# Retuning of the PEER down phase (three-pass products for all but the last four expert tiles, low halves shared between VectorE and GpSimd, a new schedule of row pairs) together with a reworked retention normalisation

A Trainium2 kernel in raw Bass, reviewed for correctness before it was run.

## The reference

~~~python
import jax, jax.numpy as jnp
from jax import lax
import numpy as np
D_MODEL = 1024
BATCH = 1
SEQ = 512
DEPTH = 1
DEC_BATCH = 8
DEC_SEQ = 16
PAST_LEN = 128
CHUNK = 64
D_CONV = D_MODEL
CONV_W = 3
RET_HEADS = 4
RET_DK = D_MODEL // RET_HEADS
RET_DV = D_MODEL // RET_HEADS
D_RET_V = RET_HEADS * RET_DV
D_MIX = D_MODEL
ROPE_BASE = 10000.0
PEER_HEADS = 8
N_KEYS = 128
N_EXPERTS = N_KEYS * N_KEYS
PEER_TOPK = 16
D_KEY = 256
D_HALF = D_KEY // 2
PEER_BLOCK = 128
EPS = 1e-6
IN_SPLITS = (D_CONV, D_CONV, D_CONV, RET_HEADS * RET_DK, RET_HEADS * RET_DK, D_RET_V, D_RET_V, D_MIX, D_MIX)
D_IN = 3 * D_CONV + 2 * RET_HEADS * RET_DK + 2 * D_RET_V + 2 * D_MIX
kernel_name = 'hybrid_conv_retention_peer_stream_step'
def _rmsnorm(x, g):
    xf = x.astype(jnp.float32)
    y = xf * lax.rsqrt(jnp.mean(xf * xf, axis=-1, keepdims=True) + EPS)
    return (y * g.astype(jnp.float32)).astype(x.dtype)
def _ret_log_decay():
    return jnp.log1p(-jnp.exp2(-5.0 - jnp.arange(RET_HEADS, dtype=jnp.float32)))
def _rope(x, pos):
    half = x.shape[-1] // 2
    inv = ROPE_BASE ** (-jnp.arange(half, dtype=jnp.float32) / half)
    ang = pos.astype(jnp.float32)[:, None] * inv[None, :]
    cos = jnp.cos(ang)[None, :, None, :]
    sin = jnp.sin(ang)[None, :, None, :]
    x1 = x[..., :half].astype(jnp.float32)
    x2 = x[..., half:].astype(jnp.float32)
    return jnp.concatenate([x1 * cos - x2 * sin, x1 * sin + x2 * cos], axis=-1)
def _ret_chunk(S, qkv):
    q, k, v = qkv
    L = q.shape[2]
    lg = _ret_log_decay()
    n = jnp.arange(L, dtype=jnp.float32)
    diff = n[:, None] - n[None, :]
    decay = jnp.where(diff >= 0, jnp.exp(lg[:, None, None] * jnp.maximum(diff, 0.0)), 0.0)
    att = jnp.einsum('bhld,bhmd->bhlm', q, k) * decay
    o = (jnp.einsum('bhlm,bhme->bhle', att, v)
         + jnp.einsum('bhld,bhde->bhle', q, S) * jnp.exp(lg[:, None] * (n + 1.0))[:, :, None])
    kw = k * jnp.exp(lg[:, None] * (L - 1.0 - n))[:, :, None]
    S_new = jnp.exp(lg * L)[:, None, None] * S + jnp.einsum('bhmd,bhme->bhde', kw, v)
    return S_new, o
def _retention(q, k, v, S0):
    b, h, L, _ = q.shape
    if L <= CHUNK:
        return _ret_chunk(S0, (q, k, v))
    nc = L // CHUNK
    def split(t):
        return jnp.moveaxis(t.reshape(b, h, nc, CHUNK, t.shape[-1]), 2, 0)
    S, o = lax.scan(_ret_chunk, S0, (split(q), split(k), split(v)))
    o = jnp.moveaxis(o, 0, 2).reshape(b, h, L, v.shape[-1])
    return S, o
def _mixer(h, conv_state, ret_state, pos, w_in, conv_w, w_out):
    b, l, _ = h.shape
    pts = np.cumsum(IN_SPLITS)[:-1].tolist()
    cb, cc, ch, q, k, v, rg, ga, gb = jnp.split(h @ w_in, pts, axis=-1)
    u = cc * ch
    ext = jnp.concatenate([conv_state.astype(u.dtype), u], axis=1)
    conv = ext[:, 0:l] * conv_w[0] + ext[:, 1:l + 1] * conv_w[1] + ext[:, 2:l + 2] * conv_w[2]
    y_conv = cb * conv
    new_conv = ext[:, -(CONV_W - 1):]
    qh = jnp.transpose(_rope(q.reshape(b, l, RET_HEADS, RET_DK), pos), (0, 2, 1, 3))
    kh = jnp.transpose(_rope(k.reshape(b, l, RET_HEADS, RET_DK), pos) * (RET_DK ** -0.5), (0, 2, 1, 3))
    vh = jnp.transpose(v.reshape(b, l, RET_HEADS, RET_DV).astype(jnp.float32), (0, 2, 1, 3))
    S, o = _retention(qh, kh, vh, ret_state.astype(jnp.float32))
    o = o * lax.rsqrt(jnp.mean(o * o, axis=-1, keepdims=True) + EPS)
    o = jnp.transpose(o, (0, 2, 1, 3)).reshape(b, l, D_RET_V).astype(h.dtype)
    y_ret = jax.nn.silu(rg) * o
    m = jax.nn.sigmoid(ga) * y_conv + jax.nn.sigmoid(gb) * y_ret
    return m @ w_out, new_conv, S.astype(ret_state.dtype)
def _peer(h, w_q, sub_keys, u_tab, v_tab):
    b, l, d = h.shape
    T = b * l
    pad = (-T) % PEER_BLOCK
    blocks = jnp.pad(h.reshape(T, d), ((0, pad), (0, 0))).reshape(-1, PEER_BLOCK, d)
    sk = sub_keys.astype(jnp.float32)
    def blk(hb):
        q = (hb @ w_q).reshape(PEER_BLOCK, PEER_HEADS, 2, D_HALF).astype(jnp.float32)
        s = jnp.einsum('thpd,pkd->thpk', q, sk)
        sv, si = lax.top_k(s, PEER_TOPK)
        cand = (sv[:, :, 0, :, None] + sv[:, :, 1, None, :]).reshape(PEER_BLOCK, PEER_HEADS, PEER_TOPK * PEER_TOPK)
        cidx = (si[:, :, 0, :, None] * N_KEYS + si[:, :, 1, None, :]).reshape(PEER_BLOCK, PEER_HEADS, PEER_TOPK * PEER_TOPK)
        ts, tp = lax.top_k(cand, PEER_TOPK)
        e = jnp.take_along_axis(cidx, tp, axis=-1)
        g = jax.nn.softmax(ts, axis=-1)
        a = jax.nn.gelu(jnp.einsum('thkd,td->thk', u_tab[e], hb).astype(jnp.float32), approximate=False)
        return jnp.einsum('thk,thkd->td', (g * a).astype(hb.dtype), v_tab[e])
    out = lax.map(blk, blocks).reshape(-1, d)[:T]
    return out.reshape(b, l, d)
def _layer(x, conv_state, ret_state, pos, norm1, w_in, conv_w, w_out, norm2, wq, sk, u_tab, v_tab):
    m, cs, rs = _mixer(_rmsnorm(x, norm1), conv_state, ret_state, pos, w_in, conv_w, w_out)
    x = x + m
    x = x + _peer(_rmsnorm(x, norm2), wq, sk, u_tab, v_tab)
    return x, cs, rs
def setup_inputs(seed: int = 0) -> dict:
    key = jax.random.key(seed)
    ks = jax.random.split(key, 15)
    nrm = jax.random.normal
    f32 = jnp.float32
    return {
        'x_prompt': nrm(ks[0], (BATCH, SEQ, D_MODEL), f32),
        'x_sample': nrm(ks[1], (DEC_BATCH, DEC_SEQ, D_MODEL), f32),
        'state_conv': nrm(ks[2], (DEPTH, DEC_BATCH, CONV_W - 1, D_CONV), f32),
        'state_ret': nrm(ks[3], (DEPTH, DEC_BATCH, RET_HEADS, RET_DK, RET_DV), f32) * RET_DK ** -0.5,
        'norm1_g': 1.0 + 0.02 * nrm(ks[4], (DEPTH, D_MODEL), f32),
        'w_in': nrm(ks[5], (DEPTH, D_MODEL, D_IN), f32) * D_MODEL ** -0.5,
        'conv_w': nrm(ks[6], (DEPTH, CONV_W, D_CONV), f32) * CONV_W ** -0.5,
        'w_out': nrm(ks[7], (DEPTH, D_MIX, D_MODEL), f32) * D_MIX ** -0.5,
        'norm2_g': 1.0 + 0.02 * nrm(ks[8], (DEPTH, D_MODEL), f32),
        'peer_wq': nrm(ks[9], (DEPTH, D_MODEL, PEER_HEADS * D_KEY), f32) * D_MODEL ** -0.5,
        'peer_subkeys': nrm(ks[10], (DEPTH, 2, N_KEYS, D_HALF), f32) * D_HALF ** -0.5,
        'peer_u': nrm(ks[11], (DEPTH, N_EXPERTS, D_MODEL), f32) * D_MODEL ** -0.5,
        'peer_v': nrm(ks[12], (DEPTH, N_EXPERTS, D_MODEL), f32) * PEER_HEADS ** -0.5,
        'final_g': 1.0 + 0.02 * nrm(ks[13], (D_MODEL,), f32),
    }
def reference(x_prompt, x_sample, state_conv, state_ret, norm1_g, w_in, conv_w, w_out, norm2_g,
              peer_wq, peer_subkeys, peer_u, peer_v, final_g):
    bp, lp, _ = x_prompt.shape
    ls = x_sample.shape[1]
    pos_p = jnp.arange(lp)
    pos_s = PAST_LEN + jnp.arange(ls)
    zero_conv = jnp.zeros((bp, CONV_W - 1, D_CONV), x_prompt.dtype)
    zero_ret = jnp.zeros((bp, RET_HEADS, RET_DK, RET_DV), x_prompt.dtype)
    xp, xs = x_prompt, x_sample
    cp_l, rp_l, cs_l, rs_l = [], [], [], []
    for i in range(DEPTH):
        ws = (norm1_g[i], w_in[i], conv_w[i], w_out[i], norm2_g[i], peer_wq[i], peer_subkeys[i], peer_u[i], peer_v[i])
        xp, cp, rp = _layer(xp, zero_conv, zero_ret, pos_p, *ws)
        xs, cs, rs = _layer(xs, state_conv[i], state_ret[i], pos_s, *ws)
        cp_l.append(cp)
        rp_l.append(rp)
        cs_l.append(cs)
        rs_l.append(rs)
    y_prompt = _rmsnorm(xp, final_g)
    y_sample = _rmsnorm(xs, final_g)
    new_conv_prompt = jnp.stack(cp_l)
    new_ret_prompt = jnp.stack(rp_l)
    new_conv_sample = jnp.stack(cs_l)
    new_ret_sample = jnp.stack(rs_l)
    return (y_prompt, y_sample, new_conv_prompt, new_ret_prompt, new_conv_sample, new_ret_sample)
_drawn_inputs = setup_inputs
def setup_inputs(seed=0):
    import zlib
    import numpy as np
    out = dict(_drawn_inputs(seed))
    spreads = {}
    factors = {}
    for name, (base, spread) in spreads.items():
        noise = np.random.default_rng([zlib.crc32(name.encode()), seed]).standard_normal(out[name].shape)
        drawn = base * np.exp(spread * noise) if base else spread * noise
        out[name] = __import__('jax').numpy.asarray(drawn.astype(out[name].dtype))
    for name, factor in factors.items():
        out[name] = (out[name] * factor).astype(out[name].dtype)
    return out
~~~

## The kernel before

This version passed the check below.

Parts that the change does not touch are left out, as marked.

~~~python
import math
from contextlib import ExitStack
import numpy as np
import concourse.bass as bass
from concourse import mybir
from concourse.alu_op_type import AluOpType as ALU
F32 = mybir.dt.float32
F32R = mybir.dt.float32r
BF16 = mybir.dt.bfloat16
U32 = mybir.dt.uint32
ACT = mybir.ActivationFunctionType
AX = mybir.AxisListType
ds = bass.ds
P = 128
D = 1024
KT = D // P
PROMPT, STREAMS, STEP = 512, 8, 16
T = PROMPT + STREAMS * STEP
TT = T // P
PT = PROMPT // P
HALF = T // 2
PAST = 128
CONV_W = 3
HEADS, DK, DV = 4, 256, 256
PH, NKEY, TOPK = 8, 128, 16
FULL, SHORT = 4, 4
SUMS = FULL * TOPK + (TOPK - FULL) * SHORT
SKIP = FULL * (TOPK - SHORT)
SIDES = 2 * PH
KW = 6
GROUP = 4
NE_GROUPS = NKEY // GROUP
EPS = 1e-6
SPLITS = {n: i * KT for i, n in enumerate(("cb", "cc", "ch", "q", "k", "v", "rg", "ga", "gb"))}
A_MIX = 9 * KT
N_WOUT = KT
A_WQ = SIDES
UB = 2 + PROMPT + STREAMS * (STEP + 2)
CW = UB - 2
BLK = 8
GT = 32
LOWEST = -3.0e38
NS = 2
ND = TT - NS
SD = NS * P
TD = T - SD
NB = TD // GT
ROWS = NS * P
QUERY_TOKENS = (slice(0, P), slice(P, SD), slice(SD, T))
PAIR = 2
NPAIR = ROWS // PAIR
SLOTS = 14
UP_BANKS = 2
BESIDE = 2
AHEAD = 2
LINES = 4
EXP_FIRST = -13
EXP_AT = {1: 7, 2: 36, 3: 64, 4: 93}
SCORES_AT = {2: 6, 3: 45, 4: 73}
PICKT_AT = {2: 41, 3: 69, 4: 98}
GATE_AT = 99
GATE_ENDS = GATE_AT + TD // (2 * BLK)
INSIDE = 9
RETRIEVAL_AT = -7.6
DOWN_RING = 2 * GROUP
HALVES = 4
GAP = 11
CYCLE = INSIDE + GAP
HOTS = 4
EARLY = 4
TURN_FIRST = (4, 2, 3, 2, 2, 2, 2, 1)
TURN_IN = (2, 0, 2, 3, 4, 1, 3, 3)
PER_HEAD = sum(TURN_IN)
PER_CONV = 6
TURNED_GB = 2 + PER_HEAD
TURNED_CONV = HEADS * PER_HEAD + TURNED_GB
N_CONV = (NKEY - TURNED_CONV) // PER_CONV
def pair_at(b):
    if b >= NPAIR_R:
        return GATE_AT + 2 + 4 * (b - NPAIR_R)
    turn, i = b // CYCLE, b % CYCLE
    e = RETRIEVAL_AT + 28.6 * turn + (0.5 + 2.0 * i if i < INSIDE else 17.3 + 0.97 * (i - INSIDE))
    return math.floor(e)
NPAIR_R = 4 * INSIDE + 3 * GAP
NPAIR_U = NPAIR_R + 6
def three(e):
    return e < NKEY - GROUP and e % 5 in (0, 2, 4)
THREES = [e for e in range(NKEY) if three(e)]
SPLIT = {e: n for n, e in enumerate(THREES)}
def pair_after(b):
    return next(e for e in range(NKEY) if b < NPAIR_U + (NPAIR - NPAIR_U) * (e + 1) // NKEY)
def rows_order():
    order = [("u", r) for r in range(AHEAD * PAIR)]
    for r in range(ROWS):
        if r + AHEAD * PAIR < ROWS:
            order.append(("u", r + AHEAD * PAIR))
        order.append(("v", r))
    return order
ORDER = rows_order()
PLACE = {item: n for n, item in enumerate(ORDER)}
def w_in_order():
    order = []
    for h in range(HEADS):
        for name in ("q", "k", "v", "rg"):
            order += [SPLITS[name] + 2 * h, SPLITS[name] + 2 * h + 1]
# ... lines 106 to 109 left out
def tables():
    f = np.float32
    half = DK // 2
    pos = np.concatenate([np.arange(PROMPT), np.tile(PAST + np.arange(STEP), STREAMS)]).astype(f)
# ... lines 114 to 154 left out
def build_program(nc, io):
    ctx = ExitStack()
    with ctx:
        v_rows = io["peer_v"].rearrange("e p d -> (e p) d")
        u_rows = nc.dram_tensor("u_rows", [NKEY * P, D], F32).ap()
# ... lines 160 to 170 left out
        def sem(name):
            return ctx.enter_context(nc.semaphore(name))
# ... lines 173 to 290 left out
        ps = ctx.enter_context(nc.psum_tensor("ps", [P, 8, 512], F32))
        gates = nc.dram_tensor("gates", [NE_GROUPS, P, NB, GROUP * GT], F32).ap()
        acts = nc.dram_tensor("acts", [NKEY, P, TD], F32).ap()
# ... lines 294 to 345 left out
        pick_ready = sem("pick_ready")
        pickT_done = sem("pickT_done")
        pickT_used = sem("pickT_used")
        onehot_ready = sem("onehot_ready")
        onehot_used = sem("onehot_used")
        gt_ready = sem("gt_ready")
        gt_stored = [sem(f"gt_stored{i}") for i in range(2)]
        g_loaded = [sem(f"g_loaded{v}") for v in range(2)]
        al_loaded = [sem(f"al_loaded{v}") for v in range(2)]
        a_stored = [sem(f"a_stored{i}") for i in range(2)]
        p_ready = sem("p_ready")
        sums_done = sem("down_sums_done")
        v_loaded = [sem(f"down_tile_loaded{i}") for i in range(DOWN_RING)]
        v_high = sem("v_high_done")
        v_split = sem("v_low_done")
        p_high = sem("p_high_done")
        p_split = sem("p_low_done")
        rows_ready = sem("row_numbers_ready")
        u_loaded = [sem(f"u_tile_loaded{i}") for i in range(2)]
        turned = sem("u_tile_turned")
        u_stored = [sem(f"u_rows_stored{i}") for i in range(3)]
        gelu_done = sem("row_gelu_only_done")
        hrow_done = sem("h_rows_done")
        hrow_ready = sem("h_rows_ready")
        row_in = [sem(f"row_loaded{i}") for i in range(SLOTS)]
        dot_one = sem("row_dot_done")
        act_done = sem("row_gelu_done")
        row_done = sem("row_added")
        y_ready = sem("y_ready")
        y_stored = [sem(f"y_stored{i}") for i in range(2)]
        fin_loaded = sem("fin_loaded")
        N_W0 = A_MIX
        N_WQ = N_W0 + N_WOUT
        A_U = A_MIX + 3 * A_WQ
        A_V = A_U + NKEY
        block = ctx.enter_context(nc.Block())
        def down_tile(e):
            i = e % DOWN_RING
            return raw[:, i, :] if i < GROUP else v_more[i - GROUP][:, :]
# ... lines 385 to 387 left out
        def _(sp):
# ... lines 389 to 429 left out
            STATES = {4: range(3), 5: range(3, 6), 6: range(6, 9)}
            def head_in(h, first, states=True):
                for t in range(8):
                    tile_in(t % GROUP, tile_of(io["w_in"], h * 8 + t), h * 2 + t // GROUP)
# ... lines 434 to 476 left out
            def plain_in(i, src):
                if i < GROUP:
                    sp.wait_ge(lo_ready, N_WQ + i - 3)
                else:
                    sp.wait_ge(a_used, A_MIX + i - 3)
                sp.dma_start(raw[:, i % GROUP, :], src).then_inc(loaded[i % GROUP], 16)
            def acts_out(e):
# ... lines 484 to 494 left out
                if g == 0:
                    for i in range(2):
                        sp.wait_ge(gt_stored[i], 16 * (NB // 2))
                for i in range(2):
                    sp.wait_ge(a_stored[i], 16 * (GROUP // 2) * (g + 1))
                src = gates[g, :, :, :]
                sp.dma_start(gr[:, g % 2, :, :, :].rearrange("p b k t -> p b (k t)"), src).then_inc(g_loaded[g % 2], 16)
                src = acts[g * GROUP:(g + 1) * GROUP, :, :].rearrange("k p t -> p k t")
                sp.dma_start(al[:, g % 2, :, :], src).then_inc(al_loaded[g % 2], 16)
            def down_in(e):
                if e < GROUP:
                    sp.wait_ge(a_used, A_V + e - 3)
                elif e < DOWN_RING:
                    sp.wait_ge(a_used, A_V)
                elif three(e - DOWN_RING):
                    sp.wait_ge(v_split, SPLIT[e - DOWN_RING] + 1)
                else:
                    sp.wait_ge(a_used, A_V + e - DOWN_RING + 1)
                sp.dma_start(down_tile(e), io["peer_v"][e, :, :]).then_inc(v_loaded[e % DOWN_RING], 16)
            for u in range(GROUP):
                down_in(u)
                acts_out(NKEY - GROUP + u)
                if u == 0:
                    group_in(0)
            group_in(1)
            for u in range(GROUP):
                down_in(GROUP + u)
            for g in range(1, NE_GROUPS):
                if g + 1 < NE_GROUPS:
                    group_in(g + 1)
                    for u in range(GROUP):
                        down_in((g + 1) * GROUP + u)
            sp.wait_ge(a_used, A_V + NKEY - GROUP)
            sp.wait_ge(row_done, ROWS)
            sp.dma_start(fin_g[:, :], io["final_g"]).then_inc(fin_loaded, 16)
# ... lines 530 to 535 left out
        def _(pool):
            def low(dst, u, n):
                pool.wait_ge(hi_ready, n + 1)
                hi, lo = dst
                nc.gpsimd.tensor_tensor(lo[u][:, :], raw[:, u, :], hi[u][:, :].bitcast(F32),
                                        ALU.subtract).then_inc(lo_ready, 1)
            def rows_low(which, tt, hf_):
                for b in range(2):
                    pool.wait_ge(h_split, which * 2 * TT + 2 * tt + b + 1)
                    f = hf_[:, b, :].rearrange("p (k t) -> p k t", k=4)
                    hs = (slice(None), slice(4 * b, 4 * b + 4), slice(tt * P, (tt + 1) * P))
                    nc.gpsimd.tensor_tensor(h_lo[hs], f, h_hi[hs].bitcast(F32), ALU.subtract).then_inc(h_ready, 1)
            A, B = (wa_hi, wa_lo), (wb_hi, wb_lo)
            for tt in range(TT):
                if tt == TT - 2:
                    low(A, 0, 0)
                rows_low(0, tt, hf)
            for u in range(1, GROUP):
                low(A, u, u)
            with pool.Fori(1, A_MIX // GROUP) as i:
                for u in range(GROUP):
                    low(A, u, i * GROUP + u)
            for u in range(GROUP):
                low(B, u, N_W0 + u)
            for u in range(GROUP):
                low(A, u, N_W0 + GROUP + u)
            for n, (kind, r_) in enumerate(ORDER):
                if kind == "u" and r_ % P == 0:
                    pool.wait_ge(rows_ready, r_ // P + 1)
                if n == 0:
                    for i in range(3):
                        pool.wait_ge(u_stored[i], 64 * ((NKEY + 2 - i) // 3))
                    pool.wait_ge(a_used, A_MIX + 1)
                if n >= SLOTS:
                    had, r_had = ORDER[n - SLOTS]
                    pool.wait_ge(dot_one if had == "u" else row_done, r_had + 1)
                nc.gpsimd.indirect_dma_start(
                    slots[n % SLOTS][:, :], None, u_rows if kind == "u" else v_rows,
                    bass.IndirectOffsetOnAxis(ap=row_id[:, r_ // P, r_ % P:r_ % P + 1], axis=0),
                ).then_inc(row_in[n % SLOTS], 16)
        @block.scalar
        def _(act):
            def high_a(u, n, a, ring_free=True):
                act.wait_ge(loaded[u], (n - u) * (16 // GROUP) + 16)
                if ring_free:
                    act.wait_ge(a_used, a - 3)
                nc.scalar.activation(wa_hi[u][:, :], raw[:, u, :], ACT.Copy).then_inc(hi_ready, 1)
            def high_b(u, n):
                act.wait_ge(loaded[u], (n - u) * (16 // GROUP) + 16)
                nc.scalar.activation(wb_hi[u][:, :], raw[:, u, :], ACT.Copy).then_inc(hi_ready, 1)
            def tile_psum(par):
                return ps[:, 2 * par:2 * par + 2, 0:HALF]
            def two(t):
                return t.rearrange("p (a b) -> p a b", a=2)
            def out_of_psum(dst, par, func, a):
                act.wait_ge(a_used, a + 1)
                nc.scalar.activation(two(dst), tile_psum(par), func).then_inc(evac, 1)
            def norm_row(which, tt):
# ... lines 594 to 639 left out
            def retention_end(g):
                act.wait_ge(st_ready, g * 9 + 9)
                act.wait_ge(ms_done, g + 1)
                nc.scalar.activation(two(sq[0]), ps[:, 5:8:2, 0:HALF], ACT.Sqrt, bias=eps[:, 0:1]).then_inc(orms_ready, 1)
            def head_tile(h, t, first=False, second=False):
                if first and t < 2:
# ... lines 646 to 683 left out
            def conv_tile(ct, u, first=False):
                if u in (0, 2) and not first:
                    act.wait_ge(cc_used if u == 0 else c_used, ct)
                out_of_psum(c_in[:, u, :], u % 2, ACT.Sigmoid if u == 3 else ACT.Copy, ct * GROUP + (HEADS * 8 + KT + u))
            def conv_tiles(ct, first=False):
# ... lines 689 to 728 left out
            def query_out(i, tok):
                act.wait_ge(a_used, A_MIX + i + 1)
                nc.scalar.activation(qpT[:, i % SIDES, tok], ps[:, 2 + i % UP_BANKS, 0:tok.stop - tok.start],
                                     ACT.Copy).then_inc(evac, 1)
            def up_evac(e):
                act.wait_ge(a_used, A_U + e + 1)
                if e >= 2:
                    act.wait_ge(a_stored[e % 2], 16 * (e // 2))
# ... lines 737 to 740 left out
            def pair_gelu(b):
# ... lines 742 to 744 left out
                if b >= LINES:
                    act.wait_ge(row_done, PAIR * (b - LINES + 1))
                for i in range(PAIR):
                    r_ = b * PAIR + i
# ... lines 749 to 751 left out
            def gate_out(n):
# ... lines 753 to 756 left out
                if n % 8 == 0 and blk_ >= 2:
                    act.wait_ge(gt_stored[blk_ % 2], 16 * (blk_ // 2))
                act.wait_ge(onehot_used, n + 1)
                src = ps[:, 4 + n % 4, :].rearrange("p (t k) -> p k t", t=4)
                at_ = (n % 8) * 4
                nc.scalar.activation(gts[blk_ % 2][:, :, at_:at_ + 4], src, ACT.Copy).then_inc(gt_ready, 1)
                if n % 8 == 7:
                    act.wait_ge(gt_ready, n + 1)
                    act.dma_start(gates[:, :, blk_, :].rearrange("g p f -> p g f"),
                                  gts[blk_ % 2][:, :, :].rearrange("p (g k) t -> p g (k t)", k=GROUP)).then_inc(gt_stored[blk_ % 2], 16)
            pair_next = 0
            for e in range(-3 * A_WQ, NKEY):
# ... lines 769 to 783 left out
            def down_high(e):
                n = SPLIT[e]
                if n == 0:
                    for blk_ in range(2):
                        act.wait_ge(gt_stored[blk_], 16 * (NB // 2))
                if n >= HALVES:
                    act.wait_ge(a_used, A_V + THREES[n - HALVES] + 1)
                act.wait_ge(v_loaded[e % DOWN_RING], 16 * (e // DOWN_RING + 1))
                nc.scalar.activation(v_hi[n % HALVES][:, :], down_tile(e), ACT.Copy).then_inc(v_high, 1)
                act.wait_ge(p_ready, e + 1)
                nc.scalar.activation(p_hi[:, e % GROUP, :], p32[:, e % GROUP, :], ACT.Copy).then_inc(p_high, 1)
# ... lines 795 to 810 left out
        def _(dve):
            line = Line(dve, dve_chain)
            def then(ins, s, value):
                ins.then_inc(s, 1)
                dve.wait_ge(s, value)
            nc.vector.memset(eps[:, :], EPS).then_inc(eps_ready, 1)
            def row_factor(which, tt, n=1):
                dve.wait_ge(rms_ready, which * TT + tt + n)
# ... lines 819 to 823 left out
                line.then(nc.vector.tensor_scalar(t_, t_, -0.5, 1.5, ALU.mult, ALU.add))
                nc.vector.tensor_tensor(r_, r_, t_, ALU.mult).then_inc(factor_ready, n)
                dve.wait_ge(factor_ready, which * TT + tt + n)
            def split_rows(which, tt, hf_, gain):
# ... lines 828 to 891 left out
            def prompt_state(g, first):
                dve.wait_ge(st_done, g * 9 + 1)
                if not first:
                    dve.wait_ge(sp_stored, g * 16)
                then(nc.vector.tensor_copy(sp_new[:, :], ps[:, 6, :]), st_ready, g * 9 + 1)
                for s in range(KW - PT, KW):
                    stream_keys(g, s)
            def stream_state(g, s):
                dve.wait_ge(st_done, g * 9 + (s + 2))
                row = s_in[:, s, :, :].rearrange("p a b -> p (a b)")
                then(nc.vector.scalar_tensor_tensor(row, row, g16[:, ds(g, 1)], ps[:, [6, 4][(s + 1) % 2], :],
                                                    ALU.mult, ALU.add), st_ready, g * 9 + (s + 2))
                if s + KW < STREAMS:
                    stream_keys(g, s + KW)
            def outputs(g, between):
                dve.wait_ge(orms_ready, g + 1)
                r_, v_ = sq[1], sq[0]
                rr, vv = (t.rearrange("p (a b) -> p a b", a=2) for t in (r_, v_))
                line.then(nc.vector.reciprocal(r_, v_))
                line.then(nc.vector.tensor_tensor(v_, r_, r_, ALU.mult))
                then(nc.vector.scalar_tensor_tensor(vv, ps[:, 5:8:2, 0:HALF], EPS, vv, ALU.add, ALU.mult),
                     ms_used, g + 1)
                between()
                line.then(nc.vector.tensor_scalar(v_, v_, -0.5, 1.5, ALU.mult, ALU.add))
                line.then(nc.vector.tensor_tensor(r_, r_, v_, ALU.mult))
                for et in range(2):
                    yr = yret[:, ds(g * 2 + et, 1), :].rearrange("p o t -> p (o t)")
                    line.then(nc.vector.tensor_tensor(o_sb[:, et, :], o_sb[:, et, :], r_, ALU.mult))
                    then(nc.vector.tensor_tensor(yr, yr, o_sb[:, et, :], ALU.mult), yret_ready, g * 2 + (et + 1))
            def gb_times(t):
                dve.wait_ge(evac, HEADS * 8 + t + 1)
                nc.vector.tensor_tensor(yret[:, t, :], yret[:, t, :], qk_raw[:, t % GROUP, :],
                                        ALU.mult).then_inc(gate_used, 1)
            dve.wait_ge(ret_consts, 16 * 6)
            turn(0, 6)
            rotate_q(0)
            turn(6, 2)
# ... lines 929 to 931 left out
                g = h - 1
                scores(g, h)
                rotate_q(h)
                turn(2, 2, h, PER_HEAD)
                rotate_k(h)
                prompt_state(g, first)
                stream_state(g, 0)
                done = 4
                for s in range(1, STREAMS):
                    stream_state(g, s)
                    n = 2 if s in (3, 5, 7) else 1
                    turn(done, n, h, PER_HEAD)
                    done += n
                outputs(g, lambda: turn(14, 2, h, PER_HEAD))
                turn(16, 2, h, PER_HEAD)
            R_PER = 2 * 5 + 1 + 3 + 2
            line.turn(0, R_PER)
            head_round(1, True)
            line.close(1)
            with dve.Fori(2, HEADS) as h:
                line.turn(h - 2, R_PER)
                head_round(h, False)
            line.close(HEADS - 2)
            scores(HEADS - 1, HEADS)
            n_gb = HEADS * PER_HEAD
            gb_times(0)
            turn(n_gb + 2, 1)
            gb_times(1)
            turn(n_gb + 3, 1)
            gb_times(2)
            turn(n_gb + 4, 1)
# ... lines 963 to 985 left out
            C_PER = 1 + 1 + 3 + 1 + 3 + 1
# ... lines 987 to 989 left out
            def conv_round(ct, turning):
# ... lines 991 to 1015 left out
                line.then(nc.vector.tensor_tensor(y[:, :], y[:, :], ga, ALU.mult))
                nc.vector.tensor_tensor(y[:, :], y[:, :], yret[:, ds(ct, 1), :].rearrange("p o t -> p (o t)"), ALU.add).then_inc(c_used, 1)
                dve.wait_ge(c_used, ct + 1)
                if turning:
# ... lines 1020 to 1022 left out
                line.then(nc.vector.tensor_scalar(mh, y[:, :], 1.0, None, ALU.mult))
                nc.vector.tensor_tensor(ml, y[:, :], mh.bitcast(F32), ALU.subtract).then_inc(m_ready, 1)
                dve.wait_ge(m_ready, ct + 1)
                if turning:
# ... lines 1027 to 1035 left out
            def add_products(stage, odd, between=()):
                between = list(between)
                for n in range(10):
# ... lines 1039 to 1042 left out
                    sl = x[:, tt, dh * 512:(dh + 1) * 512]
                    nc.vector.tensor_tensor(sl, sl, ps[:, acc_bank(n, odd), :], ALU.add).then_inc(acc_added, 1)
                    if n % 2 and n < 2 * len(between):
                        between[n // 2]()
# ... lines 1047 to 1064 left out
            def top_sixteen(rows, less, values, places, between):
# ... lines 1066 to 1084 left out
                line.then(last)
            def retrieval(tt, between=lambda: None):
                dve.wait_ge(s_done, tt + 1)
                sc = [ps[:, 4 + s // 4, (s % 4) * NKEY:(s % 4 + 1) * NKEY] for s in range(SIDES)]
# ... lines 1089 to 1103 left out
                nc.vector.tensor_tensor(ts[:, :, :], ts[:, :, :], mx[:, 0, :].unsqueeze(2).broadcast_to([P, PH, TOPK]),
                                        ALU.subtract).then_inc(ts_ready, 1)
                tpf = tp[:, :, :].rearrange("p h k -> p (h k)")
                line.mark(nc.vector.tensor_scalar(tij[:, 0, :], tpf, 4, None, ALU.logical_shift_right))
# ... lines 1108 to 1139 left out
                nc.vector.scalar_tensor_tensor(row_id[:, tt, :], pick[:, 0, :], float(NKEY), pick[:, 1, :],
                                               ALU.mult, ALU.add).then_inc(rows_ready, 1)
                dve.wait_ge(rows_ready, tt + 1)
            def picks_out(tt):
# ... lines 1144 to 1150 left out
            acc = ps[:, 0:2, :].rearrange("p a b -> p (a b)")
            def dot(r_):
                n = PLACE["u", r_]
                dve.wait_ge(row_in[n % SLOTS], 16 * (n // SLOTS + 1))
                up_row = slots[n % SLOTS][:, :]
                nc.vector.tensor_tensor_reduce(up_row, up_row, h_row[:, r_ // P, :], 1.0, 0.0, ALU.mult, ALU.add,
                                               dots[:, r_ // PAIR % LINES, r_ % PAIR:r_ % PAIR + 1]).then_inc(dot_one, 1)
            def pair_step(b):
                for i in range(PAIR):
# ... lines 1160 to 1164 left out
                    n = PLACE["v", r_]
                    dve.wait_ge(row_in[n % SLOTS], 16 * (n // SLOTS + 1))
                    down_row = slots[n % SLOTS][:, :]
                    had = x[:, r_ // P, :] if r_ % P == 0 else acc
                    out = x[:, r_ // P, :] if r_ % P == P - 1 else acc
                    if r_:
                        dve.wait_ge(row_done, r_)
                    nc.vector.scalar_tensor_tensor(out, down_row, row_w[:, b % LINES, i:i + 1], had,
                                                   ALU.mult, ALU.add).then_inc(row_done, 1)
            def onehots(blk_):
                par = blk_ % HOTS
                if blk_ >= HOTS:
                    dve.wait_ge(onehot_used, 2 * (blk_ - HOTS + 1))
                if blk_:
                    dve.wait_ge(onehot_ready, blk_)
                tok = slice(blk_ * BLK, (blk_ + 1) * BLK)
                def each(t):
# ... lines 1182 to 1189 left out
            def weigh(e):
# ... lines 1191 to 1194 left out
                if e >= GROUP:
                    dve.wait_ge(a_used, A_V + e - 3)
                p_, a_ = (t.rearrange("p (b t) -> p b t", t=GT) for t in (p32[:, u, :], al[:, g % 2, u, :]))
                nc.vector.tensor_tensor(p_, a_, gr[:, g % 2, :, u, :], ALU.mult).then_inc(p_ready, 1)
            def low_of_tile(e):
                n = SPLIT[e]
                dve.wait_ge(v_high, n + 1)
                if n >= HALVES:
                    dve.wait_ge(a_used, A_V + THREES[n - HALVES] + 1)
                nc.vector.tensor_tensor(v_lo[n % HALVES][:, :], down_tile(e), v_hi[n % HALVES][:, :].bitcast(F32),
                                        ALU.subtract).then_inc(v_split, 1)
            def low_of_gated(e):
                dve.wait_ge(p_high, SPLIT[e] + 1)
                u = e % GROUP
                nc.vector.tensor_tensor(p_lo[:, u, :], p32[:, u, :], p_hi[:, u, :].bitcast(F32),
                                        ALU.subtract).then_inc(p_split, 1)
            taken = [0]
            def next_pair():
                pair_step(taken[0])
                taken[0] += 1
            retrieval(0)
            for r_ in range(AHEAD * PAIR):
                dot(r_)
            for tt in range(1, TT):
                retrieval(tt, next_pair)
                for i in range(GAP if tt < TT - 1 else 0):
                    next_pair()
                    if i == 1 and tt >= NS:
                        picks_out(tt)
            assert taken[0] == NPAIR_R
            picks_out(TT - 1)
            for blk_ in range(TD // BLK):
                onehots(blk_)
                if blk_ % 8 == 6:
                    next_pair()
            b = taken[0]
            for e in range(NKEY):
                weigh(e)
                if three(e):
                    low_of_tile(e)
                    low_of_gated(e)
                while b < NPAIR and pair_after(b) == e:
                    pair_step(b)
                    b += 1
            def final_sums(i):
                dve.wait_ge(sums_done, i + 1)
                for dh in range(2):
                    sl = x[:, NS + i, dh * 512:(dh + 1) * 512]
                    nc.vector.tensor_tensor(sl, sl, ps[:, 2 + 2 * i + dh, :], ALU.add).then_inc(acc_added, 1)
            def final_rows(tt):
                if tt >= 1:
                    row_factor(2, tt - 1)
                    if tt == 1:
                        dve.wait_ge(fin_loaded, 16)
                    if tt >= 3:
# ... lines 1250 to 1257 left out
        def _(pe):
            def product(u, par, n, a, wait_evac=True, rows_from=None, between=lambda: None):
                pe.wait_ge(lo_ready, n + 1)
                if wait_evac:
                    pe.wait_ge(evac, a - 1)
                for hv in range(2):
                    out = ps[:, 2 * par + hv, 0:HALF]
                    tok = slice(hv * HALF, (hv + 1) * HALF)
                    if rows_from is not None:
                        pe.wait_ge(h_split, rows_from + 2 * TT - 1 + hv)
                        pe.wait_ge(h_ready, rows_from + 2 * -(-(hv + 1) * HALF // P))
                    for k in range(KT):
                        cols = slice(k * P, (k + 1) * P)
# ... lines 1271 to 1273 left out
                    if hv == 0:
                        between()
                last.then_inc(a_used, 1)
            def by_token(lhs, rhs, stage, odd, ready, first=False, between=()):
                between = list(between)
                parts = list(enumerate(zip(lhs, rhs)))
                e_ = len(parts) - 1
                def add(n, i, pair):
                    tt, dh = n // 2, n % 2
                    out = ps[:, acc_bank(n, odd), :]
# ... lines 1284 to 1302 left out
            def turn_rows(which, tt, xs_):
                pe.wait_ge(xs_ready, which * TT + tt + 1)
                for b in range(2):
                    if tt:
                        pe.wait_ge(h_ready if which else h_split, which * 2 * TT + 2 * (tt - 1) + b + 1)
                    for k in range(4):
                        cols = slice((4 * b + k) * P, (4 * b + k + 1) * P)
# ... lines 1310 to 1312 left out
            for tt in range(TT):
                turn_rows(0, tt, xs)
            def head_tile(h, t, first=False, between=lambda: None):
                product(t % GROUP, t % 2, h * 8 + t, h * 8 + t, not (first and t < 2), 0 if first and t == 0 else None,
                        between)
# ... lines 1318 to 1335 left out
                pe.wait_ge(kw_ready, g * 12 + (PT + s + 1))
                if s >= 1:
                    pe.wait_ge(st_ready, g * 9 + s)
                bank = [6, 4][(s + 1) % 2]
                for d in range(2):
                    last = nc.tensor.matmul(ps[:, bank, d * DV:(d + 1) * DV], kw[:, (PT + s) % KW, d * P:(d + 1) * P],
                                            kv[:, PT, DK:DK + DV], start=True, stop=True)
                last.then_inc(st_done, 1)
            def retention_step(g, t, first=False):
                if t == 0:
                    pe.wait_ge(qk_ready, g * 2 + 2)
                    pe.wait_ge(evac, g * 8 + 6)
                    if not first:
                        pe.wait_ge(st_ready, g * 9)
                        pe.wait_ge(ms_used, g)
                    for tt in range(4):
                        turn_kv(tt)
                if t == 1:
                    pe.wait_ge(kv_ready, g * TT + 1)
                    turn_kv(4)
                    for j in range(3):
                        pe.wait_ge(kv_ready, g * TT + (j + 2))
                        score(j)
                if t == 2:
                    pe.wait_ge(kv_ready, g * TT + 5)
                    score(3)
                    pe.wait_ge(att_ready, g * 5 + 1)
                    score(4)
                if t == 3:
                    pe.wait_ge(att_ready, g * 5 + 5)
                    for et in range(2):
# ... lines 1367 to 1386 left out
                if t == 7:
                    pe.wait_ge(sq_ready, g * 2 + 2)
                    for hv in range(2):
                        for et in range(2):
                            last = nc.tensor.matmul(ps[:, 5 + 2 * hv, 0:HALF], ones[:, :],
                                                    sq[et][:, hv * HALF:(hv + 1) * HALF], start=(et == 0), stop=(et == 1))
                    last.then_inc(ms_done, 1)
            def streams_inside(g, t):
                for s in {5: (2,), 6: (4,), 7: (6, 7)}.get(t, ()):
# ... lines 1396 to 1425 left out
            def query(i, tok):
# ... lines 1427 to 1429 left out
                for k in range(KT):
                    last = nc.tensor.matmul(ps[:, 2 + i % UP_BANKS, 0:tok.stop - tok.start], w[:, k * P:(k + 1) * P],
                                            h2[:, k, tok], start=(k == 0), stop=(k == KT - 1))
                last.then_inc(a_used, 1)
            pe.wait_ge(h_ready, 2 * TT + 2)
            for i in range(A_WQ):
# ... lines 1436 to 1462 left out
            def up(e):
                w = plain_tile(3 * A_WQ + e)
                pe.wait_ge(evac, A_U + e - UP_BANKS + 1)
                for k in range(KT):
                    last = nc.tensor.matmul(ps[:, 2 + e % UP_BANKS, 0:TD], w[:, k * P:(k + 1) * P], h2[:, k, SD:T],
                                            start=(k == 0), stop=(k == KT - 1))
                last.then_inc(a_used, 1)
            def scatter(blk_):
                par = blk_ % HOTS
                pe.wait_ge(onehot_ready, blk_ + 1)
                for q in range(2):
                    n = 2 * blk_ + q
# ... lines 1475 to 1492 left out
            for e in range(NKEY):
# ... lines 1494 to 1501 left out
                if GATE_AT <= e < GATE_ENDS:
                    for blk_ in range(2 * (e - GATE_AT), 2 * (e - GATE_AT) + 2):
                        scatter(blk_)
            pe.wait_ge(evac, A_V)
            pe.wait_ge(gt_ready, TD // 4)
            def down_tile_in(e):
                pe.wait_ge(v_loaded[e % DOWN_RING], 16 * (e // DOWN_RING + 1))
                pe.wait_ge(p_ready, e + 1)
            def down_three(e, i):
                u, n = e % GROUP, SPLIT[e] % HALVES
                tok = slice(i * P, (i + 1) * P)
                for dh in range(2):
                    out, cols = ps[:, 2 + 2 * i + dh, :], slice(dh * 512, (dh + 1) * 512)
                    nc.tensor.matmul(out, p_hi[:, u, tok], v_hi[n][:, cols], start=(e == 0), stop=False)
                    nc.tensor.matmul(out, p_hi[:, u, tok], v_lo[n][:, cols], start=False, stop=False)
                    last = nc.tensor.matmul(out, p_lo[:, u, tok], v_hi[n][:, cols], start=False, stop=False)
                return last
            def down(e, i):
                w = down_tile(e)
                for dh in range(2):
                    last = nc.tensor.matmul(ps[:, 2 + 2 * i + dh, :], p32[:, e % GROUP, i * P:(i + 1) * P],
                                            w[:, dh * 512:(dh + 1) * 512], start=(e == 0), stop=(e == NKEY - 1))
                return last
            for e in range(NKEY - GROUP):
                down_tile_in(e)
                if three(e):
                    pe.wait_ge(v_split, SPLIT[e] + 1)
                    pe.wait_ge(p_split, SPLIT[e] + 1)
                for i in range(ND):
                    last = down_three(e, i) if three(e) else down(e, i)
                last.then_inc(a_used, 1)
            for i in range(ND):
                for e in range(NKEY - GROUP, NKEY):
                    if i == 0:
                        down_tile_in(e)
                    last = down(e, i)
                last.then_inc(sums_done, 1)
OUTS = {
    "y": (T, D), "newc": (P, KT * (2 + 2 * STREAMS)),
    "sp_out": (HEADS, P, 2, DV), "ss_out": (HEADS, P, STREAMS, 2, DV),
}
def kernel(x_prompt, x_sample, state_conv, state_ret, norm1_g, w_in, conv_w, w_out, norm2_g,
# ... lines 1544 to 1569 left out
    for name, a in arrays.items():
        named["in_" + name] = a
        io[name] = nc.dram_tensor("in_" + name, a.shape, mybir.dt.from_np(a.dtype), kind="ExternalInput").ap()
    for name, shape in OUTS.items():
        io[name] = nc.dram_tensor("out_" + name, shape, F32, kind="ExternalOutput").ap()
# ... lines 1575 to 1583 left out
~~~

## The change

The down projection now uses the split high/low product for every expert tile except the last four. GpSimd takes every third low-half subtraction, slotted between its row gathers. More row pairs run beside the one-hot blocks and just before the down phase, which leaves fewer to run during it. In the retention output, VectorE copies the mean square plus EPS out of PSUM into idle `kw` space while ScalarE takes the square root, so the two PSUM banks are released sooner.

~~~diff
--- before.py
+++ after.py
@@ -52,8 +52,10 @@
 SLOTS = 14
 UP_BANKS = 2
 BESIDE = 2
 AHEAD = 2
+BESIDE_HOTS = 8
+BEFORE_DOWNS = 5
 LINES = 4
 EXP_FIRST = -13
 EXP_AT = {1: 7, 2: 36, 3: 64, 4: 93}
 SCORES_AT = {2: 6, 3: 45, 4: 73}
@@ -76,18 +78,21 @@
 TURNED_CONV = HEADS * PER_HEAD + TURNED_GB
 N_CONV = (NKEY - TURNED_CONV) // PER_CONV
 def pair_at(b):
     if b >= NPAIR_R:
-        return GATE_AT + 2 + 4 * (b - NPAIR_R)
+        i = b - NPAIR_R
+        return GATE_AT + 3 * i if i < BESIDE_HOTS else GATE_ENDS - 2 + i - BESIDE_HOTS
     turn, i = b // CYCLE, b % CYCLE
     e = RETRIEVAL_AT + 28.6 * turn + (0.5 + 2.0 * i if i < INSIDE else 17.3 + 0.97 * (i - INSIDE))
     return math.floor(e)
 NPAIR_R = 4 * INSIDE + 3 * GAP
-NPAIR_U = NPAIR_R + 6
+NPAIR_U = NPAIR_R + BESIDE_HOTS + BEFORE_DOWNS
 def three(e):
-    return e < NKEY - GROUP and e % 5 in (0, 2, 4)
+    return e < NKEY - GROUP and True
 THREES = [e for e in range(NKEY) if three(e)]
 SPLIT = {e: n for n, e in enumerate(THREES)}
+POOLS = THREES[2::3]
+LOW_AT = {e: n for part in (POOLS, [e for e in THREES if e not in POOLS]) for n, e in enumerate(part)}
 def pair_after(b):
     return next(e for e in range(NKEY) if b < NPAIR_U + (NPAIR - NPAIR_U) * (e + 1) // NKEY)
 def rows_order():
     order = [("u", r) for r in range(AHEAD * PAIR)]
@@ -357,8 +362,9 @@
         sums_done = sem("down_sums_done")
         v_loaded = [sem(f"down_tile_loaded{i}") for i in range(DOWN_RING)]
         v_high = sem("v_high_done")
         v_split = sem("v_low_done")
+        v_split_pool = sem("v_low_done_by_gpsimd")
         p_high = sem("p_high_done")
         p_split = sem("p_low_done")
         rows_ready = sem("row_numbers_ready")
         u_loaded = [sem(f"u_tile_loaded{i}") for i in range(2)]
@@ -506,9 +512,10 @@
                     sp.wait_ge(a_used, A_V + e - 3)
                 elif e < DOWN_RING:
                     sp.wait_ge(a_used, A_V)
                 elif three(e - DOWN_RING):
-                    sp.wait_ge(v_split, SPLIT[e - DOWN_RING] + 1)
+                    was = e - DOWN_RING
+                    sp.wait_ge(v_split_pool if was in POOLS else v_split, LOW_AT[was] + 1)
                 else:
                     sp.wait_ge(a_used, A_V + e - DOWN_RING + 1)
                 sp.dma_start(down_tile(e), io["peer_v"][e, :, :]).then_inc(v_loaded[e % DOWN_RING], 16)
             for u in range(GROUP):
@@ -558,9 +565,22 @@
             for u in range(GROUP):
                 low(B, u, N_W0 + u)
             for u in range(GROUP):
                 low(A, u, N_W0 + GROUP + u)
+            def low_of_tile(e):
+                n = SPLIT[e]
+                pool.wait_ge(v_high, n + 1)
+                if n >= HALVES:
+                    pool.wait_ge(a_used, A_V + THREES[n - HALVES] + 1)
+                nc.gpsimd.tensor_tensor(v_lo[n % HALVES][:, :], down_tile(e), v_hi[n % HALVES][:, :].bitcast(F32),
+                                        ALU.subtract).then_inc(v_split_pool, 1)
+            lows = list(POOLS)
             for n, (kind, r_) in enumerate(ORDER):
+                if n >= SLOTS:
+                    had, r_had = ORDER[n - SLOTS]
+                    b = r_had // PAIR - (AHEAD if had == "u" else 0)
+                    while b >= NPAIR_U and lows and lows[0] <= pair_after(b) + 1:
+                        low_of_tile(lows.pop(0))
                 if kind == "u" and r_ % P == 0:
                     pool.wait_ge(rows_ready, r_ // P + 1)
                 if n == 0:
                     for i in range(3):
@@ -572,8 +592,10 @@
                 nc.gpsimd.indirect_dma_start(
                     slots[n % SLOTS][:, :], None, u_rows if kind == "u" else v_rows,
                     bass.IndirectOffsetOnAxis(ap=row_id[:, r_ // P, r_ % P:r_ % P + 1], axis=0),
                 ).then_inc(row_in[n % SLOTS], 16)
+            for e in lows:
+                low_of_tile(e)
         @block.scalar
         def _(act):
             def high_a(u, n, a, ring_free=True):
                 act.wait_ge(loaded[u], (n - u) * (16 // GROUP) + 16)
@@ -903,15 +925,17 @@
                                                     ALU.mult, ALU.add), st_ready, g * 9 + (s + 2))
                 if s + KW < STREAMS:
                     stream_keys(g, s + KW)
             def outputs(g, between):
+                dve.wait_ge(ms_done, g + 1)
+                kept = kw[:, :, :].rearrange("p a b -> p (a b)")[:, 0:T]
+                then(nc.vector.tensor_scalar(kept.rearrange("p (a b) -> p a b", a=2), ps[:, 5:8:2, 0:HALF], EPS, None,
+                                             ALU.add), ms_used, g + 1)
                 dve.wait_ge(orms_ready, g + 1)
                 r_, v_ = sq[1], sq[0]
-                rr, vv = (t.rearrange("p (a b) -> p a b", a=2) for t in (r_, v_))
                 line.then(nc.vector.reciprocal(r_, v_))
                 line.then(nc.vector.tensor_tensor(v_, r_, r_, ALU.mult))
-                then(nc.vector.scalar_tensor_tensor(vv, ps[:, 5:8:2, 0:HALF], EPS, vv, ALU.add, ALU.mult),
-                     ms_used, g + 1)
+                line.then(nc.vector.tensor_tensor(v_, kept, v_, ALU.mult))
                 between()
                 line.then(nc.vector.tensor_scalar(v_, v_, -0.5, 1.5, ALU.mult, ALU.add))
                 line.then(nc.vector.tensor_tensor(r_, r_, v_, ALU.mult))
                 for et in range(2):
@@ -943,9 +967,9 @@
                     turn(done, n, h, PER_HEAD)
                     done += n
                 outputs(g, lambda: turn(14, 2, h, PER_HEAD))
                 turn(16, 2, h, PER_HEAD)
-            R_PER = 2 * 5 + 1 + 3 + 2
+            R_PER = 2 * 5 + 2 + 3 + 2
             line.turn(0, R_PER)
             head_round(1, True)
             line.close(1)
             with dve.Fori(2, HEADS) as h:
@@ -1224,15 +1248,18 @@
             assert taken[0] == NPAIR_R
             picks_out(TT - 1)
             for blk_ in range(TD // BLK):
                 onehots(blk_)
-                if blk_ % 8 == 6:
+                if blk_ % 6 == 4:
                     next_pair()
+            for _ in range(BEFORE_DOWNS):
+                next_pair()
             b = taken[0]
             for e in range(NKEY):
                 weigh(e)
                 if three(e):
-                    low_of_tile(e)
+                    if e not in POOLS:
+                        low_of_tile(e)
                     low_of_gated(e)
                 while b < NPAIR and pair_after(b) == e:
                     pair_step(b)
                     b += 1
@@ -1347,8 +1374,9 @@
                     pe.wait_ge(evac, g * 8 + 6)
                     if not first:
                         pe.wait_ge(st_ready, g * 9)
                         pe.wait_ge(ms_used, g)
+                        pe.wait_ge(orms_ready, g)
                     for tt in range(4):
                         turn_kv(tt)
                 if t == 1:
                     pe.wait_ge(kv_ready, g * TT + 1)
@@ -1524,9 +1552,9 @@
                 return last
             for e in range(NKEY - GROUP):
                 down_tile_in(e)
                 if three(e):
-                    pe.wait_ge(v_split, SPLIT[e] + 1)
+                    pe.wait_ge(v_split_pool if e in POOLS else v_split, LOW_AT[e] + 1)
                     pe.wait_ge(p_split, SPLIT[e] + 1)
                 for i in range(ND):
                     last = down_three(e, i) if three(e) else down(e, i)
                 last.then_inc(a_used, 1)
~~~

## The check

The check is the build for the chip, then a run in the instruction-level simulator with its race detector on. The run must end, and the outputs must be finite and agree with the reference within bounds. The ways it can end:

A. it passes
B. a data race: two accesses to the same memory (SBUF, PSUM or DRAM) that nothing orders, a PSUM bank conflict among them
C. a semaphore race: a wait that different increments can meet, or an increment or clear that is not ordered with a wait and can change what the wait sees
D. deadlock or hang: instructions wait on each other for ever, whether the build finds the cycle, the simulator stops, or the run times out
E. NaN or inf turns up in an output or on the way
F. wrong values: finite, but they differ from the reference by more than the check allows
G. a read of memory that was never written or still holds another tile's data, or an access out of bounds
H. the build refuses the kernel: no space, an operand or instruction that the hardware rules do not allow, or a check of the builder such as low-precision accumulation
I. the chip stops the program with an error

## The review, before the run

**PSUM banks 5 and 7 in `outputs` (least trusted).**
- VectorE used to wait for `orms_ready` before reading `ps[:, 5:8:2, 0:HALF]`. It now waits only for `ms_done`.
- ScalarE's Sqrt in `retention_end` reads the same banks after `ms_done` and `st_ready`. Nothing orders the two reads.
- They cannot disturb each other's data in program terms. However, the Trainium skill's PSUM page counts a ScalarE read against a VectorE read of one bank and quadrant as a collision on silicon. A detector that pairs reads with reads would stop here; one that needs a write would not.
- The next PE write is covered. `retention_step` at `t == 0` waits for `ms_used` and now also `orms_ready`, because `ms_used` no longer implies that the Sqrt is done. The visible later PE users of those banks follow VectorE work that comes after its own `orms_ready` wait.

**`kw` as scratch.**
- `kept` is the first 640 of 6*256 columns: slots 0, 1 and half of 2. These held streams 2, 3 and 4.
- VectorE has waited `st_done` up to `g * 9 + 9` in `stream_state(g, 7)`, so PE has finished with them.
- `stream_keys` runs on VectorE. The next head's keys appear to be written there too, after the `line.then` that reads `kept`.
- The allocation of `kw` and its dtype are not shown. Absence of a `bitcast` suggests plain F32.

**Chain count.** `outputs` now has 2 + 3 + 2 = 7 `line.then` calls instead of 6, and `R_PER` goes from 16 to 17. This matches.

**Low-half counts.**
- `THREES` is 0..123 and `SPLIT[e] = e`. `POOLS` is 2, 5, …, 122 (41 tiles), leaving 83 for VectorE.
- `LOW_AT` indexes each part, and each engine increments only its own semaphore in ascending order.
- SP and PE choose the semaphore by the same membership test.

**Buffers of the split.**
- `v_lo[n % 4]` is rewritten only after `a_used >= A_V + e - 3`, on either engine.
- `v_hi` is rewritten after the same wait; PE's completion of that tile implies that the low half was read.
- A ring tile is reloaded after its low half is done.
- `p_hi` and `p_lo` are protected by the `a_used` wait in `weigh`.
- GpSimd's read of the tile is ordered after the load through `v_high`.
- Its first write, tile 2, follows `v_high >= 3`. That implies `gt_stored` and `p_ready >= 2`, so earlier phases are finished.
- The operand form matches the existing GpSimd `low`.

**Deadlock on GpSimd.**
- Pair b owns `ORDER` positions 4b+4..4b+7 away from the tail, so its slots gate gathers 4b+18..4b+21.
- Before them GpSimd does lows up to E+1, with E = `pair_after(b)`. VectorE reaching E needs PE through E-4, hence lows through E-4: available.
- Low E+1 needs `v_high` for E+1, so VectorE must reach `weigh(E)` and PE must finish E-3. That needs only pair steps before b, whose rows are already issued (through pair b+2).
- The first case is b = 82, E = 2, low 2. The last slot wait is pair 123 at E = 116. Tiles 119 and 122 are left for the trailing loop.

**Pair schedule.**
- `NPAIR_U` = 69+8+5 = 82. Blocks 4, 10, …, 46 give exactly 8 steps, then 5 more.
- `pair_at` gives 99, 102, …, 120, then 121..125, increasing and below 128.
- Gelu of pair 69+i needs the dots from step 67+i, after block 6i-8. At that point ScalarE has drained gates through block 6i-1, so no cycle forms.
- Pair 78 at e = 122 needs step 76 after block 46, which needs scatter 42 at e = 120. Also safe.

**Numerics.** Dropping low times low for more tiles costs about one fp32 rounding. Tile 0 still starts the accumulation and tile 127 still ends it. The normalisation computes the same formula.

The read pair on banks 5 and 7 is the only access left unordered. Since neither side writes, a pass is more likely than a report.

A 0.63, B 0.23, C 0.02, D 0.05, E 0.01, F 0.03, G 0.01, H 0.01, I 0.01

Forecast: A

## The result

The version failed with a data race.

~~~text
PsumBankConflict: PSUM bank conflict (core 0): DVE READ(ps) and the earlier Activation READ(ps) both use PSUM bank 5, partitions 0-31, and nothing orders them: the earlier instruction is Activation instruction #60 and engine DVE is only synchronized with Activation instructions through #57. Two engines may not access one 2048-byte PSUM bank within the same 32-partition quadrant at the same time, reads included and whether or not their bytes overlap (here partitions 0-127 on Activation and 0-127 on DVE): the bank is one single-ported RAM per partition and the hardware does not arbitrate. On trn2 the NEFF runs to completion and NRT reports TRAINIUM_NC_ERROR_TYPE_PSUM_COLLISION (NRT_EXEC_COMPLETED_WITH_ERR, code 1004), a colliding read can return corrupted data and a colliding Activation or DVE write is mostly dropped; measured for every pairing of a PE write, an Activation read or write and a DVE read or write in one block, clean across quadrants and across banks. Order the two with a semaphore wait, or put them on different banks. (neuron-cc's scheduler fences such pairs, in a pass concourse does not run; Tile serializes the accesses to each PSUM bank.)
Prior Instruction I-4947 : ACT Activation wait:S[ms_done]>=R[Activation_tmp_4944] out=[dt.float32@b36_84_set:[[1408, 128], [1, 640]]] in=[dt.float32@ps_set+2560:[[4096, 128], [1024, 2], [1, 320]], dt.float32@b20_68_set:[[1, 128], [1, 1]], 1, 0] func=ActivationFunctionType.Sqrt  update:S[orms_ready]++1
Current Instruction I-7705 : DVE TensorScalarPtr wait:S[ms_done]>=1 out=[dt.float32@b35_83_set:[[1536, 128], [1, 640]]] in=[dt.float32@ps_set+2560:[[4096, 128], [1024, 2], [1, 320]], 0.000001] op0=AluOpType.add reverse0=False op1=AluOpType.bypass reverse1=False apply_transpose=False is_tensor_scalar_addr=False is_scalar_tensor_tensor=False is_tensor_tensor_scan=False negate_second_output=False  update:S[ms_used]++1
~~~

## The repair

A later version passed the same check. Against the failing version:

~~~diff
--- before.py
+++ after.py
@@ -920,23 +920,22 @@
                     stream_keys(g, s)
             def stream_state(g, s):
                 dve.wait_ge(st_done, g * 9 + (s + 2))
                 row = s_in[:, s, :, :].rearrange("p a b -> p (a b)")
                 then(nc.vector.scalar_tensor_tensor(row, row, g16[:, ds(g, 1)], ps[:, [6, 4][(s + 1) % 2], :],
                                                     ALU.mult, ALU.add), st_ready, g * 9 + (s + 2))
                 if s + KW < STREAMS:
                     stream_keys(g, s + KW)
             def outputs(g, between):
-                dve.wait_ge(ms_done, g + 1)
+                dve.wait_ge(orms_ready, g + 1)
                 kept = kw[:, :, :].rearrange("p a b -> p (a b)")[:, 0:T]
                 then(nc.vector.tensor_scalar(kept.rearrange("p (a b) -> p a b", a=2), ps[:, 5:8:2, 0:HALF], EPS, None,
                                              ALU.add), ms_used, g + 1)
-                dve.wait_ge(orms_ready, g + 1)
                 r_, v_ = sq[1], sq[0]
                 line.then(nc.vector.reciprocal(r_, v_))
                 line.then(nc.vector.tensor_tensor(v_, r_, r_, ALU.mult))
                 line.then(nc.vector.tensor_tensor(v_, kept, v_, ALU.mult))
                 between()
                 line.then(nc.vector.tensor_scalar(v_, v_, -0.5, 1.5, ALU.mult, ALU.add))
                 line.then(nc.vector.tensor_tensor(r_, r_, v_, ALU.mult))
                 for et in range(2):
                     yr = yret[:, ds(g * 2 + et, 1), :].rearrange("p o t -> p (o t)")
@@ -1369,19 +1368,18 @@
                                             kv[:, PT, DK:DK + DV], start=True, stop=True)
                 last.then_inc(st_done, 1)
             def retention_step(g, t, first=False):
                 if t == 0:
                     pe.wait_ge(qk_ready, g * 2 + 2)
                     pe.wait_ge(evac, g * 8 + 6)
                     if not first:
                         pe.wait_ge(st_ready, g * 9)
                         pe.wait_ge(ms_used, g)
-                        pe.wait_ge(orms_ready, g)
                     for tt in range(4):
                         turn_kv(tt)
                 if t == 1:
                     pe.wait_ge(kv_ready, g * TT + 1)
                     turn_kv(4)
                     for j in range(3):
                         pe.wait_ge(kv_ready, g * TT + (j + 2))
                         score(j)
                 if t == 2:
~~~

## Which parts matter

Each of these was run through the same check:

- only the part of the repair at lines 929 to 929 (from `dve.wait_ge(ms_done, g + 1)`) of the failing version: passed the check
- only the part of the repair at lines 933 to 933 (from `dve.wait_ge(orms_ready, g + 1)`) of the failing version: failed with a data race, as before
- only the part of the repair at lines 1378 to 1378 (from `pe.wait_ge(orms_ready, g)`) of the failing version: failed with a data race, as before

## Why

**The fault.** In `outputs`, the VectorE read of the mean-square banks was moved ahead of its wait on ScalarE.

Before the change, `dve.wait_ge(orms_ready, g + 1)` came first, and the read of `ps[:, 5:8:2, 0:HALF]` followed in the `scalar_tensor_tensor`. After the change the order is `dve.wait_ge(ms_done, g + 1)`, then a `tensor_scalar` that reads the same banks into `kept`, and only then `dve.wait_ge(orms_ready, g + 1)`.

The other reader is the Sqrt in `retention_end`. It waits `act.wait_ge(ms_done, g + 1)`, reads `ps[:, 5:8:2, 0:HALF]`, and signals with `.then_inc(orms_ready, 1)`.

**Why nothing orders them.** PE's `last.then_inc(ms_done, 1)` releases both engines. The Sqrt's other wait, `act.wait_ge(st_ready, g * 9 + 9)`, is met by VectorE itself in `stream_state(g, 7)`, before `outputs` starts. Neither wait makes one of the two reads come after the other. `orms_ready` is the semaphore that the Sqrt raises, and VectorE now looks at it after its own read.

**The message.** Both operands are `ps_set+2560` with `[1024, 2], [1, 320]`. 2560 / 512 is bank 5, the step of 1024 reaches bank 7, and 320 is `HALF`. All 128 partitions are used on both sides, so every quadrant is shared.

The VectorE instruction waits `S[ms_done]>=1` and updates `ms_used`. With `g + 1` equal to 1 this is `g` = 0, from `head_round(1, True)`, which stands outside the `Fori`. VectorE was known to be behind Activation instruction #57 only, and the Sqrt is #60. The Sqrt's wait value is in a register, so the message alone does not give its trip.

**The repair.** The run with only line 929 changed passed. That line replaces `dve.wait_ge(ms_done, g + 1)` with `dve.wait_ge(orms_ready, g + 1)`.

The Sqrt raises `orms_ready` on completion, so its read is over before the VectorE read begins. The Sqrt itself waited for `ms_done`, so VectorE is still ordered after PE's sums. This is a cure, because the two reads can no longer overlap.

What it gives up is the overlap of the PSUM copy with the Sqrt. `ms_used` is still raised before the reciprocal chain, so the release comes earlier in VectorE's order than in the version before the change.

**The other two parts of the repair.** Each alone failed with the data race as before.
- Removing the later `dve.wait_ge(orms_ready, g + 1)` at 933 only drops a repetition once 929 is in place. Alone it also leaves the reciprocal of `sq[0]` without its wait.
- Removing `pe.wait_ge(orms_ready, g)` at 1378 is tidying. Once the VectorE read follows the Sqrt, `ms_used` implies that the Sqrt has finished. With the early VectorE read, `ms_used` implied no such thing, and the PE wait had a purpose.

**The rest of the change.** The GpSimd low halves, `LOW_AT`, the pair schedule, the wider `three`, `kept` in `kw` and `R_PER` have no part in this failure. All of them stand unchanged in the version that passed with line 929 alone.

**Not settled.** The message names bank 5 only. Bank 7 is read by the same two instructions under the same waits, but no separate report is shown. How far the two reads overlap in time is not shown either.

## On a chip

Yes, whenever the two reads overlap in time: the PSUM page of the Trainium skill records a ScalarE read against a VectorE read of one bank and quadrant as raising `PSUM_COLLISION`, with the run ending in status 1004 and colliding readers mostly getting wrong data. Here that could spoil the Sqrt's input or `kept`, and so the retention normalisation. How often they would overlap in this kernel was not run on a chip.

## The review in hindsight

The review found the cause and forecast another letter. It named banks 5 and 7 as least trusted, wrote that "Nothing orders the two reads", cited the collision rule, and still gave A 0.63 against B 0.23.

The step that went wrong is "Since neither side writes, a pass is more likely than a report." The review had named both kinds of detector and judged the kind that needs a writer likelier. For ordinary memory a race does need a writer. For a PSUM bank the rule it had just cited counts reads against reads.

"They cannot disturb each other's data in program terms" is right as qualified, and the review went straight on to the collision. What it left out is that the same page says colliding readers mostly get wrong data.

The code held a further hint, which the review also wrote down. The version before the change had `dve.wait_ge(orms_ready, g + 1)` ahead of VectorE's read of these banks, which kept the two engines apart. The change put the read ahead of that wait, and the `ms_done` wait it added does not order the read with the Sqrt.

The remaining findings (low-half counts, slot order, pair schedule, `kw` reuse, `R_PER`) agree with the run in which line 929 alone made the version pass.

## What to carry to other kernels

When a change moves a PSUM read ahead of a wait, list every other engine that touches that bank and quadrant, readers included, and name the semaphore that keeps each apart. Two consumers released by the same producer's semaphore are not ordered with each other by that semaphore. For PSUM, two unordered reads of one bank and quadrant on different engines conflict just as a read and a write do, so "neither side writes" does not close the question.
